# A change to a kernel

A Trainium2 kernel in raw Bass. Each change is traced through the code before it is run; then its result is given, and at the end why.

## The inputs

From the reference program:

~~~python
D_MODEL = 1024
BATCH = 1
SEQ = 256
DEPTH = 2
CHUNK = 64
Q_BLOCK = 128
HEAD_DIM = 64
FOX_HEADS = 12
FOX_WIDTH = FOX_HEADS * HEAD_DIM
DIFF_HEADS = 6
DIFF_QK_WIDTH = DIFF_HEADS * 2 * HEAD_DIM
DIFF_V_DIM = 2 * HEAD_DIM
DIFF_V_WIDTH = DIFF_HEADS * DIFF_V_DIM
MEM_HEADS = 4
MEM_WIDTH = MEM_HEADS * HEAD_DIM
MEM_TOKENS = 256
MIX_WIDTH = FOX_WIDTH + MEM_WIDTH
ROPE_THETA = 500000.0
ROT_DIM = HEAD_DIM // 4
D_FF = 256 * ((8 * D_MODEL // 3 + 255) // 256)
N_EXPERTS = 8
TOP_K = 2
EXPERT_FF = 7 * D_MODEL // 2
N_A = DEPTH // 2
N_B = DEPTH - N_A
N_DENSE = (DEPTH + 1) // 2
N_MOE = DEPTH // 2
EPS = 1e-5
MAX_START = 4096
kernel_name = "yoco_fox_diffattn_mem_moe_trunk"
_drawn_inputs = setup_inputs
def setup_inputs(seed: int = 0) -> dict:
    key = jax.random.key(seed)
    ks = jax.random.split(key, 26)
    f32 = jnp.float32
    def w(k, shape, fan_in):
        return jax.random.normal(k, shape, f32) * (fan_in ** -0.5)
    def gain(k, shape):
        return 1.0 + 0.02 * jax.random.normal(k, shape, f32)
    start = jax.random.randint(ks[2], (BATCH, 1), 0, MAX_START, dtype=jnp.int32)
    positions = start + jnp.arange(SEQ, dtype=jnp.int32)[None, :]
    a_cols = 3 * FOX_WIDTH + FOX_HEADS + MEM_WIDTH
    return {
        "x": jax.random.normal(ks[0], (BATCH, SEQ, D_MODEL), f32),
        "mem": jax.random.normal(ks[1], (BATCH, MEM_TOKENS, D_MODEL), f32),
        "positions": positions,
        "mix_norm_g": gain(ks[3], (DEPTH, D_MODEL)),
        "ffn_norm_g": gain(ks[4], (DEPTH, D_MODEL)),
        "mem_norm_g": gain(ks[5], (DEPTH, D_MODEL)),
        "w_mem_kv": w(ks[6], (DEPTH, D_MODEL, 2 * MEM_WIDTH), D_MODEL),
        "w_out": w(ks[7], (DEPTH, MIX_WIDTH, D_MODEL), MIX_WIDTH),
        "w_in_a": w(ks[8], (N_A, D_MODEL, a_cols), D_MODEL),
        "b_forget": 0.1 * jax.random.normal(ks[9], (N_A, FOX_HEADS), f32),
        "w_q_b": w(ks[10], (N_B, D_MODEL, DIFF_QK_WIDTH + MEM_WIDTH), D_MODEL),
        "lambda_q1": 0.1 * jax.random.normal(ks[11], (N_B, HEAD_DIM), f32),
        "lambda_k1": 0.1 * jax.random.normal(ks[12], (N_B, HEAD_DIM), f32),
        "lambda_q2": 0.1 * jax.random.normal(ks[13], (N_B, HEAD_DIM), f32),
        "lambda_k2": 0.1 * jax.random.normal(ks[14], (N_B, HEAD_DIM), f32),
        "subln_g": gain(ks[15], (N_B, DIFF_V_DIM)),
        "kv_norm_g": gain(ks[16], (D_MODEL,)),
        "w_kv_shared": w(ks[17], (D_MODEL, DIFF_QK_WIDTH + DIFF_V_WIDTH), D_MODEL),
        "w_gate_up_dense": w(ks[18], (N_DENSE, D_MODEL, 2 * D_FF), D_MODEL),
        "w_down_dense": w(ks[19], (N_DENSE, D_FF, D_MODEL), D_FF),
        "w_router": w(ks[20], (N_MOE, D_MODEL, N_EXPERTS), D_MODEL),
        "w_gate_up_moe": w(ks[21], (N_MOE, N_EXPERTS, D_MODEL, 2 * EXPERT_FF), D_MODEL),
        "w_down_moe": w(ks[22], (N_MOE, N_EXPERTS, EXPERT_FF, D_MODEL), EXPERT_FF),
        "final_norm_g": gain(ks[23], (D_MODEL,)),
    }
def setup_inputs(seed=0):
    import zlib
    import numpy as np
    out = dict(_drawn_inputs(seed))
    spreads = {}
    factors = {'mem_norm_g': 5.764,
     'subln_g': 18.918,
     'kv_norm_g': 2.936,
     'final_norm_g': 8.448,
     'ffn_norm_g': 3.191}
    for name, (base, spread) in spreads.items():
        noise = np.random.default_rng([zlib.crc32(name.encode()), seed]).standard_normal(out[name].shape)
        drawn = base * np.exp(spread * noise) if base else spread * noise
        out[name] = __import__('jax').numpy.asarray(drawn.astype(out[name].dtype))
    for name, factor in factors.items():
        out[name] = (out[name] * factor).astype(out[name].dtype)
    return out
~~~

## The kernel

This version passes the check below. Parts that the changes do not touch are left out, as marked.

~~~python
import math
from contextlib import ExitStack
import concourse.bass as bass
from concourse import mybir
import numpy as np
P = 128
F32, F32R, BF16 = mybir.dt.float32, mybir.dt.float32r, mybir.dt.bfloat16
I32, U32 = mybir.dt.int32, mybir.dt.uint32
ALU, ACT, AX = mybir.AluOpType, mybir.ActivationFunctionType, mybir.AxisListType
D, SEQ, MEM = 1024, 256, 256
KC = D // P
NT = SEQ // P
HD = 64
FOX_H, DIFF_H, MEM_H = 12, 6, 4
FOX_W, MEM_W = FOX_H * HD, MEM_H * HD
DV = 2 * HD
D_FF, N_EXP, E_FF = 2816, 8, 3584
ROT = 16
HALF = ROT // 2
# ... lines 20 to 24 left out
UNIT = 2048
RAW, SPLIT = 6, 3
AHEAD = 4
WIDE = 256
PROJ = ([("mk", 0), ("mv", 0), ("qm", 0)]
# ... lines 30 to 42 left out
EXTRAS = [U_MOE + MOE_UNITS * (N_EXP - 1) + pos for pos in (2, 8, 14, 20)]
# ... lines 44 to 54 left out
HEADS0 = [("mem", h) for h in range(MEM_H)] + [("fox", h) for h in range(FOX_H)]
# ... lines 56 to 65 left out
MEM_SPANS = ((0, 0, MEM), (1, MEM, 2 * MEM))
SELF_SPANS = ((1, 0, SEQ), (0, SEQ, SEQ + P))
def spans_of(kind):
    return MEM_SPANS if kind == "mem" else SELF_SPANS
# ... lines 70 to 131 left out
def build(nc, x, mem, positions, mix_norm_g, ffn_norm_g, mem_norm_g, w_mem_kv, w_out, w_in_a, b_forget, w_q_b,
          lambda_q1, lambda_k1, lambda_q2, lambda_k2, subln_g, kv_norm_g, w_kv_shared, w_gate_up_dense,
          w_down_dense, w_router, w_gate_up_moe, w_down_moe, final_norm_g, out):
    with ExitStack() as ctx:
        def sb(name, shape, dt=F32):
            return ctx.enter_context(nc.sbuf_tensor(name, shape, dt))
        def sem(name):
            return ctx.enter_context(nc.semaphore(name))
        raw = sb("raw", [P, RAW, UNIT])
        whi = sb("whi", [P, SPLIT, UNIT], F32R)
        wlo = sb("wlo", [P, SPLIT, UNIT], F32R)
        X = sb("X", [P, NT, D])
        hn = sb("hn", [P, NT, D])
        gain = sb("gain", [P, D])
        op_hi = [sb(f"op_hi{i}", [P, KC, SEQ], F32R) for i in range(2)]
        op_lo = [sb(f"op_lo{i}", [P, KC, SEQ], F32R) for i in range(2)]
        tok = sb("tok", [P, NT, D])
        attn = sb("attn", [P, len(EXTRAS) - 1, UNIT])
        def part(i, lo, hi, chunks):
            return attn[:, i, lo:hi].rearrange("p (c n) -> p c n", c=chunks)
        qT, kT, v = part(0, 0, 2 * FOX_W, 6), part(1, 0, 2 * FOX_W, 6), part(2, 0, 2 * FOX_W, NT)
        qmT = part(0, 2 * FOX_W, UNIT, 2)
        mkT = [sb("mkT0", [P, 2, MEM]), part(1, 2 * FOX_W, UNIT, 2)]
        mv = [sb("mv0", [P, 2, MEM_W]), part(2, 2 * FOX_W, UNIT, 2)]
        extra_slot = [attn[:, i, :] for i in range(len(EXTRAS) - 1)] + [tok[:].rearrange("p t d -> p (t d)")]
        gain_row = [gain[0:1, :], attn[0:1, 2, 0:D]]
        prob = [sb(f"prob{i}", [P, 512]) for i in range(AHEAD)]
# ... lines 159 to 162 left out
        gate_act, h2 = prob[0:2], probT[0:2]
        slot_oh = sb("slot_oh", [P, NT, P], F32R)
        slot_ohT = sb("slot_ohT", [P, SEQ], F32R)
        mix_gain = attn[:, 2, 0:D]
        small_T = prob[3][0:FOX_H, 0:SEQ]
        spare = [prob[0], prob[1], prob[2], probT[0]]
        y_last = prob[3]
        xT = [prob[1], prob[2], prob[3], probT[1]]
        spare6 = [prob[0], probT[0], prob[0], probT[0]]
        xg_hi, xg_lo = op_hi[1][:, :, 0:P], op_lo[1][:, :, 0:P]
        ye_hi, ye_lo = op_hi[1][:, :, P:2 * P], op_lo[1][:, :, P:2 * P]
        ident = sb("ident", [P, P])
        ident_bf = sb("ident_bf", [P, P], BF16)
        upper = sb("upper", [P, SEQ])
# ... lines 177 to 181 left out
        small_w = sb("small_w", [P, KC, FOX_H])
        small_hi = sb("small_hi", [P, KC, FOX_H], F32R)
        small_lo = sb("small_lo", [P, KC, FOX_H], F32R)
        router_w = sb("router_w", [P, KC, N_EXP])
        router_g = sb("router_g", [P, KC])
        b_f = sb("b_f", [P, FOX_H])
        subln = sb("subln", [P, DV])
        lam_v = attn[:, 1, 2 * FOX_W:2 * FOX_W + 4 * HD].rearrange("p (a n) -> p a n", a=4)
# ... lines 190 to 192 left out
        inv_f = sb("inv_f", [P, HALF])
        ang = sb("ang", [P, 3, NT, HALF])
        cosv = sb("cosv", [P, NT, HALF])
        sinv = sb("sinv", [P, NT, HALF])
        turn = sb("turn", [P, NT, HALF])
        rot = tok[:, :, FOX_W + DV:D].rearrange("p t (a h n) -> p a t h n", a=4, h=4)
        stat = sb("stat", [P, 8, 4, NT])
# ... lines 200 to 207 stand in the diff
        o_sq = tok[:, :, FOX_W:FOX_W + DV]
        o_ss = sb("o_ss", [P, 4, NT * DIFF_H])
        top = sb("top", [P, NT, 8])
        top_i = sb("top_i", [P, NT, 8], U32)
        top_f = sb("top_f", [P, NT, 8])
        gates = sb("gates", [P, NT, 4])
        oh = sb("oh", [P, 2, NT, N_EXP])
        comb = sb("comb", [P, NT, N_EXP])
        member = sb("member", [P, NT, N_EXP + 1])
        member_bf = sb("member_bf", [P, NT, N_EXP], BF16)
        rank = sb("rank", [P, NT, N_EXP + 1])
        iota8 = sb("iota8", [P, N_EXP])
        tok_f = sb("tok_f", [P, NT, 2])
        tok_id = sb("tok_id", [P, NT, 2], F32R)
# ... lines 222 to 227 stand in the diff
        known = sb("known", [P, 2, NT])
        share = sb("share", [P, 2, NT])
        back_of = sb("back_of", [P, 2, NT], I32)
        over = sb("over", [P, 2])
        over_i = sb("over_i", [P, 1], I32)
        bank = [ctx.enter_context(nc.psum_tensor(f"bank{i}", [P, 512], F32)) for i in range(8)]
# ... lines 234 to 247 left out
        consts = sem("consts")
        scale_ready, tok_ready = sem("scale_ready"), sem("tok_ready")
        router_in, router_ready = sem("router_in"), sem("router_ready")
        xT_act, xT_dve = sem("xT_act"), sem("xT_dve")
        ident_ready = sem("ident_ready")
        masks = sem("masks")
# ... lines 254 to 260 stand in the diff
        tr_ready = sem("tr_ready")
        fill_hi = sem("fill_hi")
        fill_lo = sem("fill_lo")
        proj_out = sem("proj_out")
        flT_ready, flT_out = sem("flT_ready"), sem("flT_out")
        fl_ready, fl_sum, fl_ln, logf_ready = sem("fl_ready"), sem("fl_sum"), sem("fl_ln"), sem("logf_ready")
        cum_ready, ncum_ready = sem("cum_ready"), sem("ncum_ready")
# ... lines 268 to 271 left out
        score_ready = sem("score_ready")
        rowmax = sem("rowmax")
        exp_done = sem("exp_done")
        prob_ready = sem("prob_ready")
        pT_ready = sem("pT_ready")
# ... lines 277 to 301 left out
        def rows(w):
            return w.rearrange("(k p) n -> p k n", p=P)
        mem_kv_v = [rows(w_mem_kv[i]) for i in range(2)]
        in_a_v, q_b_v, kv_v = rows(w_in_a[0]), rows(w_q_b[0]), rows(w_kv_shared)
        out_v = [rows(w_out[i]) for i in range(2)]
        gu_v, down_v = rows(w_gate_up_dense[0]), rows(w_down_dense[0])
        def proj_source(p):
# ... lines 309 to 313 left out
            if what in ("q", "k", "v"):
                c += FOX_W * "qkv".index(what)
                return in_a_v[:, :, c:c + WIDE]
            if what == "qm" and i == 0:
                return in_a_v[:, :, 3 * FOX_W + FOX_H:3 * FOX_W + FOX_H + MEM_W]
            if what == "qm":
                return q_b_v[:, :, FOX_W:FOX_W + MEM_W]
            if what == "rows":
# ... lines 322 to 343 left out
        def _(sp):
            def load(c, turns, src, shape):
# ... lines 346 to 354 left out
                sp.dma_start(dst, src).then_inc(landed, 16)
            for t in range(NT):
                sp.dma_start(tok[:, t, :], mem[0, P * t:P * (t + 1), :]).then_inc(mem_in[t], 16)
            for p in range(P_KV):
                load(unit_of(p), 0, proj_source(p), 2 if PROJ[p][0] == "rows" else KC)
                if p == 0:
                    sp.dma_start(X[:], x[0].rearrange("(t p) d -> p t d", p=P)).then_inc(x_in, 16)
            def ffn_load(kind, j, turns=0, moved=0):
                c = U_FFN + ffn_pos(kind, j)
                if kind == "D":
                    src = down_v[:, bass.ds(2 * (j + moved), 2), :]
# ... lines 366 to 378 left out
            def expert_loads(ps):
                def expert(e, extra=False):
# ... lines 381 to 384 left out
                    def go(kind, j):
                        for a in range(2):
                            c = base + moe_pos(kind, j, a)
                            if kind == "D":
                                src = dn_e[:, 4 * j + 2 * a:4 * j + 2 * a + 2, :]
                            else:
                                col = (E_FF if kind == "U" else 0) + 512 * j
                                src = gu_e[:, 4 * a:4 * a + 4, col:col + 512]
                            if extra == is_extra(c):
                                load(c, turns, src, 2 if kind == "D" else 4)
# ... lines 395 to 419 left out
        def _(pool):
            gains = [mem_norm_g[0], mix_norm_g[0], mem_norm_g[1], ffn_norm_g[0], kv_norm_g, mix_norm_g[1],
                     ffn_norm_g[1], final_norm_g]
            def load_gain(n, applied):
                pool.wait_ge(hn_ready, applied)
                g = gains[n].rearrange("(a d) -> a d", a=1)
                pool.dma_start(gain[:], g.to_broadcast([P, D])).then_inc(gain_in, 16)
            g = nc.gpsimd
            g.memset(ones_row, 1.0).then_inc(ones_ready, 1)
            g.memset(ident[:], 0.0).then_inc(masks, 1)
            g.memset(warm[:], 1.0).then_inc(masks, 1)
            pool.wait_ge(masks, 2)
            g.affine_select(out=ident[:], in_=ident[:], compare_op=ALU.not_equal, fill=1.0, base=0,
                            pattern=[[-1, P]], channel_multiplier=1).then_inc(ident_ready, 1)
            g.memset(upper[:], 1.0).then_inc(masks, 1)
            g.memset(ones_bf[:], 1.0).then_inc(masks, 1)
            g.memset(causal[:], 0.0).then_inc(masks, 1)
            g.memset(chunked[:], 0.0).then_inc(masks, 1)
            pool.wait_ge(masks, 6)
            g.affine_select(out=upper[:], in_=upper[:], compare_op=ALU.is_ge, fill=0.0, base=0,
                            pattern=[[1, SEQ]], channel_multiplier=-1).then_inc(masks, 1)
            g.affine_select(out=causal[:], in_=causal[:], compare_op=ALU.is_ge, fill=NEG, base=0,
                            pattern=[[-1, P]], channel_multiplier=1).then_inc(masks, 1)
            g.affine_select(out=chunked[:], in_=chunked[:], compare_op=ALU.is_ge, fill=NEG, base=-HD,
                            pattern=[[0, HD]], channel_multiplier=1).then_inc(masks, 1)
            pool.wait_ge(masks, 9)
            pool.wait_ge(ident_ready, 1)
            g.tensor_copy(ident_bf[:], ident[:]).then_inc(masks, 1)
            g.tensor_copy(upper_bf[:], upper[:, 0:P]).then_inc(masks, 1)
            g.iota(iota8[:], pattern=[[1, N_EXP]], base=0, channel_multiplier=0,
                   allow_small_or_imprecise_dtypes=True).then_inc(masks, 1)
            for i in range(HALF):
# ... lines 452 to 459 stand in the diff
                (b_f[:], b_forget[0:1, :].to_broadcast([P, FOX_H])),
                (subln[:], subln_g[0:1, :].to_broadcast([P, DV])),
                (pos_i[:], positions[0].rearrange("(t p) -> p t", p=P)),
            ] + [(lam_v[:, i, :], l[0:1, :].to_broadcast([P, HD]))
                 for i, l in enumerate((lambda_q1, lambda_k1, lambda_q2, lambda_k2))]
            assert len(smalls) == N_SMALL
            pool.wait_ge(raw_in[2], 16)
            pool.wait_ge(x_in, 16)
            with nc.allow_non_contiguous_dma("small columns"):
                for dst, src in smalls:
# ... lines 470 to 480 stand in the diff
                   allow_small_or_imprecise_dtypes=True).then_inc(slots_ready, 1)
            pool.wait_ge(pv_ready, N0)
            pool.dma_start(mix_gain, mix_norm_g[1:2, :].to_broadcast([P, D])).then_inc(mix_gain_in, 16)
            load_gain(4, 16)
            pool.wait_ge(mix_gain_in, 16)
            pool.wait_ge(gain_in, 16 * 2)
            for n, dst, g1 in ((4, hn, gain[:]), (5, tok, mix_gain)):
                for h in range(2):
                    cols = slice(512 * h, 512 * (h + 1))
                    pool.wait_ge(x_added, 3 + h)
                    g.tensor_tensor(dst[:, 1, cols], X[:, 1, cols], g1[:, cols], ALU.mult).then_inc(kv_gained, 1)
            pool.wait_ge(kv_gained, 4)
            load_gain(6, 22)
            pool.wait_ge(gain_in, 16 * 3)
            for t in range(NT):
                pool.wait_ge(x_out, 6 + 2 * t)
                g.tensor_tensor(hn[:, t, :], X[:, t, :], gain[:], ALU.mult).then_inc(hn_gained, 1)
            pool.wait_ge(hn_gained, NT)
            load_gain(7, 28)
# ... lines 500 to 518 left out
            for t in range(NT):
                pool.wait_ge(norm_ss, norm_count(7, t))
                g.tensor_tensor(hn[:, t, 512:D], X[:, t, 512:D], gain[:, 512:D], ALU.mult).then_inc(hn_gained, 1)
        @block.scalar
        def _(act):
            a = nc.scalar
            own = [0]
            def step(ins):
                own[0] += 1
                ins.then_inc(act_step, 1)
                act.wait_ge(act_step, own[0])
            def split_hi(c, turns=0):
                if is_extra(c):
                    src = extra_slot[EXTRAS.index(c)]
                    act.wait_ge(extra_in[EXTRAS.index(c)], 16)
                else:
                    r = ring(c)
                    src = raw[:, r % RAW, :]
# ... lines 537 to 539 left out
                a.copy(whi[:, c % SPLIT, :], src).then_inc(hi_ready, 1)
            def sqrt_table():
                a.activation(warm[:], warm[:], ACT.Sqrt)
            def square_piece(t, cols, i, dst=spare):
                return a.activation(dst[2 * t + i][:], X[:, t, cols], ACT.Square, accum_out=ss_part[:, t, i:i + 1])
# ... lines 545 to 547 left out
            def norm_squares(n, src, ready):
                if n:
                    act.wait_ge(tr_ready, 4 * n)
                for t in range(NT):
                    act.wait_ge(ready[min(t, len(ready) - 1)], 16)
                    a.activation(hn[:, t, :], src[:, t, :], ACT.Square,
                                 accum_out=stat[:, n, 0, t:t + 1]).then_inc(norm_ss, 1)
# ... lines 555 to 579 left out
            act.wait_ge(ident_ready, 1)
# ... lines 581 to 584 left out
            norm_squares(1, X, [x_in])
            split_until(3)
            norm_fill_hi(1)
            split_until(4)
            act.wait_ge(small_in, 16 * N_SMALL)
            a.copy(small_hi[:], small_w[:]).then_inc(small_hi_ready, 1)
# ... lines 591 to 603 stand in the diff
                act.wait_ge(pT_ready, s + 1)
                if s >= 2:
                    act.wait_ge(pv_ready, s - 1)
                a.copy(probT[s % 2][:, 0:w], bank[2][:, 0:w]).then_inc(pT_out, 1)
            def pair_hi0(pr):
                act.wait_ge(pv_ready, 2 * pr + 2)
                a.copy(op_hi[FILL_BUF[2]][:, pair_chunk(pr), :],
                       bank[3][:, 0:SEQ]).then_inc(fill_hi, 1)
# ... lines 612 to 616 left out
            step(a.activation(fg[:, 1], fg[:, 1], ACT.Exp))
            a.activation(fg[:, 1], fg[:, 1], ACT.Ln, bias=1.0).then_inc(fl_ln, 1)
            for s in range(N0 + 1):
# ... lines 620 to 628 left out
                if s == 10:
                    act.wait_ge(lam_ready, 1)
                    a.activation(lam[:, 2:4], lam[:, 0:2], ACT.Exp).then_inc(lam_exp, 1)
# ... lines 632 to 642 left out
            def exp1(g):
                act.wait_ge(rowmax, S1 + g + 1)
                act.wait_ge(pT_ready, R1 + (head_of(g - AHEAD) + 1 if g >= AHEAD else 0))
                pr, b = prob[g % AHEAD], bank[g % 2]
                for t, c0, c1 in spans_of(SETS1[g][0]):
                    ins = a.activation(pr[:, c0:c1], b[:, c0:c1], ACT.Exp, bias=negm[:, S1 + g, t:t + 1],
                                       accum_out=rsum[:, S1 + g, t:t + 1])
                ins.then_inc(exp_done, 1)
            def copy1(i):
                w = 512 if HEADS1[i][0] == "mem" else 384
                act.wait_ge(pT_ready, R1 + i + 1)
# ... lines 654 to 656 left out
            def mem_pair_hi(pr):
                act.wait_ge(pv_ready, R1 + 2 * pr + 2)
                a.copy(y1(op_hi, 6 + pr), bank[3][:, 0:SEQ]).then_inc(fill_hi, 1)
            def head_squares(h):
# ... lines 661 to 663 left out
                for t in range(NT):
                    i = 4 * (h // 2) + 2 * t + h % 2
                    ins = a.activation(o_sq[:, t, :], tok[:, t, DV * h:DV * (h + 1)], ACT.Square,
                                       accum_out=o_ss[:, 0, i:i + 1])
# ... lines 668 to 713 left out
            for n in (4, 5):
# ... lines 715 to 717 left out
                a.activation(dst[:, 1, :], dst[:, 1, :], ACT.Copy, scale=stat[:, 4, 3, 1:2]).then_inc(hn_ready, 2)
# ... lines 719 to 754 left out
            def scale_rows(t):
                act.wait_ge(hn_gained, t + 1)
                act.wait_ge(scale_ready, t + 1)
                a.activation(hn[:, t, :], hn[:, t, :], ACT.Copy, scale=stat[:, 6, 3, t:t + 1]).then_inc(hn_ready, 2)
            def gate_exps():
                act.wait_ge(top_ready, 1)
                a.activation(gates[:, :, 1], gates[:, :, 0], ACT.Exp).then_inc(gate_exp, 1)
# ... lines 762 to 772 left out
            def experts_act(ps):
# ... lines 774 to 796 left out
                def one_hot_T(e):
                    act.wait_ge(tb_ready, tb + turn * e + tb_count(ps, "oneT"))
                    a.copy(slot_ohT[:], bank[tb_bank(ps, "oneT")][:, 0:SEQ]).then_inc(ohT_out, 1)
# ... lines 800 to 870 left out
            for t in range(NT):
                act.wait_ge(last_scale, t + 1)
                act.wait_ge(hn_gained, NT + t + 1)
                a.activation(hn[:, t, 512:D], hn[:, t, 512:D], ACT.Copy,
                             scale=stat[:, 7, 3, t:t + 1]).then_inc(hn_done, 1)
        @block.vector
        def _(dve):
            d = nc.vector
            own = [0]
            def step(ins):
                own[0] += 1
                ins.then_inc(dve_step, 1)
                dve.wait_ge(dve_step, own[0])
            def split_lo(c, turns=0):
                dve.wait_ge(hi_ready, c + RAW * turns + 1)
                src = extra_slot[EXTRAS.index(c)] if is_extra(c) else raw[:, ring(c) % RAW, :]
                d.tensor_tensor(wlo[:, c % SPLIT, :], src, whi[:, c % SPLIT, :].bitcast(F32),
                                ALU.subtract).then_inc(lo_ready, 1)
# ... lines 889 to 892 left out
            def norm_mean(n, t, parts=0):
# ... lines 894 to 896 left out
                d.tensor_scalar(stat[:, n, 1, t:t + 1], stat[:, n, 0, t:t + 1], 1.0 / D, EPS, ALU.mult,
                                ALU.add).then_inc(norm_var, 1)
# ... lines 899 to 924 left out
            def sum_norm(n, banks, ready, counts, done):
                for q in range(4):
# ... lines 927 to 930 left out
                    d.tensor_tensor(X[:, t, cols], X[:, t, cols], bank[banks + q][:], ALU.add).then_inc(done, 1)
# ... lines 932 to 938 left out
            def norm_fill_lo(n, parts=range(4)):
                f = NORM_FILL[n]
                hi, lo = op_hi[FILL_BUF[f]], op_lo[FILL_BUF[f]]
                for g in parts:
                    t, h = g // 2, g % 2
                    dve.wait_ge(fill_hi, int(FILL[f]) - 3 + g)
                    d.tensor_tensor(lo[:, 4 * h:4 * h + 4, t * P:(t + 1) * P],
                                    bank[g][:].rearrange("p (c n) -> p c n", c=4),
                                    hi[:, 4 * h:4 * h + 4, t * P:(t + 1) * P].bitcast(F32),
                                    ALU.subtract).then_inc(fill_lo, 1)
# ... lines 949 to 973 left out
            norm_dve(1, X)
# ... lines 975 to 980 left out
            d.tensor_tensor(small_lo[:], small_w[:], small_hi[:].bitcast(F32), ALU.subtract).then_inc(small_lo_ready, 1)
            split_until(5)
            def lambda_dots():
# ... lines 984 to 986 left out
                d.tensor_reduce(lam[:, 0:2], lam4[:, :, 0, :], AX.X, ALU.add).then_inc(lam_ready, 1)
                d.tensor_scalar(subln[:], subln[:], 1.0 - LAM_INIT, None, ALU.mult)
            def forget_sums():
                dve.wait_ge(fl_ready, 1)
                for t in range(NT):
                    ins = d.tensor_tensor(fg[:, 0, t, :], bank[7][:, FOX_H * t:FOX_H * (t + 1)], b_f[:], ALU.add)
# ... lines 993 to 995 left out
            def forget_logs():
                dve.wait_ge(fl_ln, 1)
                dve.wait_ge(fl_sum, 1)
                d.scalar_tensor_tensor(out=fg[:, 2], in0=fg[:, 0], scalar=0.0, in1=fg[:, 1], op0=ALU.min,
                                       op1=ALU.subtract).then_inc(logf_ready, 1)
            def lambda_value():
                dve.wait_ge(lam_exp, 1)
                step(d.tensor_tensor(lam[:, 4:5], lam[:, 3:4], lam[:, 2:3], ALU.subtract))
                step(d.tensor_scalar(lam[:, 5:6], lam[:, 4:5], LAM_INIT, None, ALU.subtract))
# ... lines 1005 to 1012 left out
            def angles(w):
                two_pi = 2 * math.pi
                c1 = 6.28125
                c2 = float(np.float32(np.float64(two_pi - c1) * 2 ** 20 // 1 / 2 ** 20))
                c3 = float(np.float32(two_pi - c1 - c2))
                magic = float(3 * 2 ** 22)
                step(d.tensor_scalar(turn[:], ang[:, 0], 1.0 / two_pi, 0.25 * (w - 1), ALU.mult, ALU.add))
                step(d.tensor_scalar(turn[:], turn[:], magic, None, ALU.add))
                step(d.tensor_scalar(turn[:], turn[:], magic, None, ALU.subtract))
                prev = ang[:, 0]
                for c in (c1, c2, c3):
                    step(d.scalar_tensor_tensor(out=ang[:, w], in0=turn[:], scalar=-c, in1=prev, op0=ALU.mult,
                                                op1=ALU.add))
                    prev = ang[:, w]
                if w == 2:
                    step(d.tensor_scalar(ang[:, w], ang[:, w], math.pi / 2, None, ALU.add))
                ins = d.tensor_scalar(ang[:, w], ang[:, w], 3.1415925, -3.1415925, ALU.min, ALU.max)
                if w == 2:
# ... lines 1031 to 1048 stand in the diff
                step(d.reciprocal(rinv[:, s, :], rsum[:, s, :]))
                pr = prob[s % 3]
                for t, c0, c1 in spans_of(HEADS0[s][0]):
                    ins = d.tensor_scalar(pr[:, c0:c1], pr[:, c0:c1], rinv[:, s, t:t + 1], None, ALU.mult)
                ins.then_inc(prob_ready, 1)
            def pair_lo0(pr):
                c = pair_chunk(pr)
                dve.wait_ge(fill_hi, int(FILL[1]) + pr + 1)
                d.tensor_tensor(op_lo[FILL_BUF[2]][:, c, :], bank[3][:, 0:SEQ],
                                op_hi[FILL_BUF[2]][:, c, :].bitcast(F32), ALU.subtract).then_inc(fill_lo, 1)
# ... lines 1059 to 1074 stand in the diff
            split_until(7)
            normalise0(0)
            take(P_A)
            for s in range(N0 + 1):
                for u in ended_in(s):
                    if PROJ[u][0] != "rows":
# ... lines 1081 to 1106 left out
                if s == 11:
                    lambda_value()
                    dve.wait_ge(router_in, 32)
                    d.tensor_tensor(router_w[:], router_w[:], router_g[:].unsqueeze(2).to_broadcast([P, KC, N_EXP]),
# ... lines 1111 to 1119 left out
            def max1(g):
                dve.wait_ge(score_ready, S1 + g + 1)
                b = bank[g % 2]
                for t, c0, c1 in spans_of(SETS1[g][0]):
                    ins = d.tensor_reduce(negm[:, S1 + g, t:t + 1], b[:, c0:c1], AX.X, ALU.max, negate=True)
                ins.then_inc(rowmax, 1)
            def normalise1(i):
                kind, _ = HEADS1[i]
# ... lines 1128 to 1130 left out
                if kind == "diff":
                    step(d.reciprocal(rinv[:, g - 1:g + 1, :], rsum[:, g - 1:g + 1, :]))
                    p1, p2 = prob[(s - 1) % AHEAD], prob[s % AHEAD]
                    d.tensor_scalar(rinv[:, g, :], rinv[:, g, :], neg_lam, None, ALU.mult)
                    for t, c0, c1 in SELF_SPANS:
                        ins = d.tensor_scalar(p1[:, c0:c1], p1[:, c0:c1], rinv[:, g - 1, t:t + 1], None, ALU.mult)
# ... lines 1137 to 1149 left out
            def applied_dve(i):
                kind, h = HEADS1[i]
                if kind == "diff":
                    dve.wait_ge(pv_ready, R1 + i + 1)
                    d.tensor_copy(o4[:, :, h, :],
                                  bank[3][:, 0:SEQ].rearrange("p (t n) -> p t n", t=NT)).then_inc(o_out, 1)
                elif h % 2:
                    c = 6 + h // 2
                    dve.wait_ge(fill_hi, int(FILL[5]) + h // 2 + 1)
                    d.tensor_tensor(y1(op_lo, c), bank[3][:, 0:SEQ], y1(op_hi, c).bitcast(F32),
                                    ALU.subtract).then_inc(fill_lo, 1)
            def head_var(pr):
                dve.wait_ge(o_squared, 2 * pr + 2)
                d.tensor_scalar(o_ss[:, 1, 4 * pr:4 * pr + 4], o_ss[:, 0, 4 * pr:4 * pr + 4], 1.0 / DV, EPS, ALU.mult,
                                ALU.add).then_inc(o_var, 1)
# ... lines 1165 to 1174 left out
            def head_pair_lo(pr):
                dve.wait_ge(fill_hi, int(FILL[5]) + 3 + pr)
                d.tensor_tensor(op_lo[KV_BUF][:, 2 * pr:2 * pr + 2, :],
                                bank[OT_BANK[pr]][:].rearrange("p (c n) -> p c n", c=2),
                                op_hi[KV_BUF][:, 2 * pr:2 * pr + 2, :].bitcast(F32), ALU.subtract).then_inc(fill_lo, 1)
            def tile_fill_lo(n, t):
                hi, lo = op_hi[FILL_BUF1[n - 4]], op_lo[FILL_BUF1[n - 4]]
                for h in range(2):
                    dve.wait_ge(fill_hi, int(FILL[4]) + 4 * t + 2 * (n - 4) + h + 1)
                    d.tensor_tensor(lo[:, 4 * h:4 * h + 4, t * P:(t + 1) * P],
                                    bank[TR_BANK1[n - 4][t] + h][:].rearrange("p (c n) -> p c n", c=4),
                                    hi[:, 4 * h:4 * h + 4, t * P:(t + 1) * P].bitcast(F32),
                                    ALU.subtract).then_inc(fill_lo, 1)
            def add_tile(q):
                t, cols = q // 2, slice(512 * (q % 2), 512 * (q % 2 + 1))
                dve.wait_ge(*[(acc_ready, 4), (acc_ready, 5), (acc_ready, 6), (unit_used, U_KV)][q])
                d.tensor_tensor(X[:, t, cols], X[:, t, cols], bank[q][:], ALU.add).then_inc(x_added, 1)
            def rotate(p, count):
# ... lines 1193 to 1202 left out
                d.tensor_tensor(x2, rot[:, 2], rot[:, 3], ALU.add).then_inc(rot_ready, 1)
# ... lines 1204 to 1220 left out
            def ffn_h2_lo(j, moved=0):
                dve.wait_ge(h2_hi, j + 1 + moved)
                d.tensor_tensor(h2T_lo[j % 2][:], h2[j % 2][:], h2T_hi[j % 2][:].bitcast(F32),
                                ALU.subtract).then_inc(h2_lo, 1)
# ... lines 1225 to 1307 left out
            def add_rows(q):
                t, cols = q // 2, slice(512 * (q % 2), 512 * (q % 2 + 1))
                dve.wait_ge(*[(acc_ready, 7), (acc_ready, 8), (acc_ready, 9), (unit_used, U_MOE)][q])
                d.tensor_tensor(X[:, t, cols], X[:, t, cols], bank[4 + q][:], ALU.add).then_inc(x_out, 1)
# ... lines 1312 to 1338 left out
            d.tensor_tensor(member_bf[:], oh[:, 0], oh[:, 1], ALU.add).then_inc(member_ready, 1)
# ... lines 1340 to 1386 left out
            def experts_dve(ps):
# ... lines 1388 to 1399 left out
                def halves(use, count, hi, lo, ready, done):
                    for i in range(2):
                        dve.wait_ge(ready, count + i + 1)
                        b = bank[tb_bank(ps, f"gather{i}")] if use == "gather" else bank[i]
                        d.tensor_tensor(lo[:, 4 * i:4 * i + 4, :], b[:].rearrange("p (c n) -> p c n", c=4),
                                        hi[:, 4 * i:4 * i + 4, :].bitcast(F32), ALU.subtract).then_inc(done, 1)
                def output_lo(e):
                    halves("output", 2 * (yb + e) - 2, ye_hi, ye_lo, ye_hi_ready, ye_lo_ready)
                def add_back(e, i):
# ... lines 1409 to 1413 left out
                    d.scalar_tensor_tensor(out=X[:, t, cols], in0=bank[tb_bank(ps, f"back{i}")][:],
                                           scalar=comb[:, t, bass.ds(e - 1, 1)], in1=X[:, t, cols],
                                           op0=ALU.mult, op1=ALU.add).then_inc(x_added, 1)
                def add_stored(i, t):
                    dve.wait_ge(back_in, 16 * NT * (i + 1))
                    dve.wait_ge(x_added, 4 + NT * i)
                    d.scalar_tensor_tensor(out=X[:, t, :], in0=hn[:, t, :], scalar=share[:, i, t:t + 1],
                                           in1=X[:, t, :], op0=ALU.mult, op1=ALU.add).then_inc(x_added, 1)
                def expert(e, turns, first=False, final=False):
# ... lines 1423 to 1426 left out
                    def evac_T(j):
                        dve.wait_ge(h2_hi, hb + MOE_STEPS * e + j + 1)
                        d.tensor_tensor(h2T_lo[j % 2][:], bank[tb_bank(ps, f"T{j}")][:], h2T_hi[j % 2][:].bitcast(F32),
                                        ALU.subtract).then_inc(h2_lo, 1)
# ... lines 1431 to 1511 left out
            def close():
                dve.wait_ge(ye_hi_ready, 1)
                d.tensor_tensor(ye_lo[:, 0:4, :], bank[0][:].rearrange("p (c n) -> p c n", c=4),
                                ye_hi[:, 0:4, :].bitcast(F32), ALU.subtract).then_inc(ye_lo_ready, 1)
# ... lines 1516 to 1534 left out
        def _(pe):
# ... lines 1536 to 1571 left out
            def project(p, parts=(0, 1)):
                what, _ = PROJ[p]
# ... lines 1574 to 1601 left out
            def out_rows(p, parts=(0, 1), between=None):
                _, i = PROJ[p]
# ... lines 1604 to 1634 left out
            def small_product(dst, f, lo_col, hi_col):
                hi, lo = op_hi[FILL_BUF[f]], op_lo[FILL_BUF[f]]
                return product(dst[0:hi_col - lo_col, 0:SEQ],
                               [((small_hi[:, k, lo_col:hi_col], small_lo[:, k, lo_col:hi_col]),
                                 (hi[:, k, :], lo[:, k, :])) for k in range(KC)])
            def small_transposes(dst, n):
                for t in range(NT):
                    last = m.transpose(dst[:, n * t:n * (t + 1)], small_T[0:n, P * t:P * (t + 1)], ident[0:n, 0:n])
                return last
            def mem_scores(c, mk):
                for t in range(NT):
                    for i in range(2):
# ... lines 1647 to 1649 left out
                        if t == NT - 1:
                            mm.then_inc(score_ready, 1)
            def self_scores(c):
                for t, c0, c1 in SELF_SPANS:
                    for i in range(2):
                        rows_i = slice(HD * i, HD * (i + 1))
                        m.matmul(bank[i][:, c0:c1], qT[rows_i, c, P * t:P * (t + 1)], kT[rows_i, c, 0:c1 - c0],
# ... lines 1657 to 1669 stand in the diff
                if kind == "mem":
# ... lines 1671 to 1678 stand in the diff
            def transposes0(s):
                kind, _ = HEADS0[s]
                pe.wait_ge(prob_ready, s + 1)
                if s:
                    pe.wait_ge(pT_out, s)
                for i in range(4 if kind == "mem" else 3):
                    j = block_of(kind, i)
                    tr = m.transpose(bank[2][:, P * j:P * (j + 1)], prob[s % 3][:, P * i:P * (i + 1)], ident[:])
                tr.then_inc(pT_ready, 1)
            def values0_pair(s):
                kind, h = HEADS0[s]
                pr = s // 2
                pe.wait_ge(pT_out, s + 2)
                if kind == "fox" and h % 4 == 0:
# ... lines 1693 to 1696 left out
                val = v if kind == "fox" else mv[0]
                for k in range(2):
                    for i in range(2):
                        rows_i = slice(HD * i, HD * (i + 1))
                        cols = slice(HD * (h + i), HD * (h + i + 1))
                        q0 = P if kind == "fox" and k == 1 else 0
                        mm = m.matmul(b[rows_i, q0:SEQ], val[:, k, cols], probT[i][:, SEQ * k:SEQ * k + SEQ - q0],
# ... lines 1704 to 1706 left out
            def score1_pair(g):
# ... lines 1708 to 1715 left out
                if kind == "mem":
                    return mem_scores(c, mkT[1])
                self_scores(c)
                for i in range(2):
                    m.matmul(bank[i][:, P:SEQ + P].rearrange("p (t n) -> p t n", t=NT)[:, :, HD:P], ident_bf[:],
                             chunked[:].unsqueeze(1).to_broadcast([P, NT, HD]), start=False,
                             stop=True).then_inc(score_ready, 1)
            def transposes1(i):
                kind, _ = HEADS1[i]
# ... lines 1725 to 1729 left out
                src = prob[(last_set(i) - (kind == "diff")) % AHEAD]
                for c in range(4 if kind == "mem" else 3):
                    j = block_of(kind, c)
                    tr = m.transpose(bank[2][:, P * j:P * (j + 1)], src[:, P * c:P * (c + 1)], ident[:])
                tr.then_inc(pT_ready, 1)
# ... lines 1735 to 1765 left out
            def heads_T(j):
                src = head_cols(PROJ.index((("kd", "qd")[j % 2], j // 2)))
# ... lines 1768 to 1770 left out
                head_transposes(bank[7], lambda t, c: src[:, t, P * c:P * (c + 1)]).then_inc(qk_tr, 1)
# ... lines 1772 to 1777 left out
            def tile_transposes(n, t):
                src = (hn, tok)[n - 4]
# ... lines 1780 to 1786 left out
            def forget_cum():
# ... lines 1788 to 1791 left out
                m.matmul(b[0:FOX_H, SEQ + P:2 * SEQ], fg[:, 2, 1, :], upper[:, 0:P], start=False,
                         stop=True).then_inc(cum_ready, 1)
# ... lines 1794 to 1800 left out
            pe.wait_ge(ident_ready, 1)
# ... lines 1802 to 1809 left out
            small_product(bank[7], 1, 0, FOX_H).then_inc(flT_ready, 1)
# ... lines 1811 to 1813 left out
            small_transposes(bank[7], FOX_H).then_inc(fl_ready, 1)
# ... lines 1815 to 2152 left out
~~~

## The check

Each version is built for the chip and then run in the instruction-level simulator with its race detector on. The run must end, and the outputs must be finite and agree with the reference within bounds. A version can fail by a data race, a semaphore race, a deadlock, NaN or inf, wrong values, a read of memory that it has not written, or a refusal by the build. The simulator fills memory that was never written with NaN and refuses most reads of bytes that still belong to an earlier tile.

## Change 1, to the kernel above

~~~diff
--- before.py
+++ after.py
@@ -200,8 +200,8 @@
         ss_part = sb("ss_part", [P, NT, 4])
         warm = sb("warm", [P, 1])
         fg = sb("fg", [P, 3, NT, FOX_H])
-        ncum = sb("ncum", [P, SEQ + P], F32R)
-        pick = sb("pick", [P, FOX_H], F32R)
+        ncum = sb("ncum", [FOX_H, SEQ])
+        decay = [prob[3][:].rearrange("p (i n) -> p i n", i=2), part(2, 2 * FOX_W, UNIT, 2)]
         negm = sb("negm", [P, 32, NT])
         rsum = sb("rsum", [P, 32, NT])
         rinv = sb("rinv", [P, 32, NT])
@@ -222,6 +222,7 @@
         row_of = sb("row_of", [P, 1], I32)
         hn_rows = nc.dram_tensor("hn_rows", (SEQ, D), F32).ap()
         xg_rows, ye_rows = hn[:, 0, :], hn[:, 1, :]
+        cum_rows = nc.dram_tensor("cum_rows", (FOX_H, SEQ), F32).ap()
         y_rows = nc.dram_tensor("y_rows", ((N_EXP - 1) * P, D), F32).ap()
         place = sb("place", [P, 2, NT, N_EXP])
         slot_of = sb("slot_of", [P, 2, NT])
@@ -254,7 +255,7 @@
         small_hi_ready, small_lo_ready = sem("small_hi_ready"), sem("small_lo_ready")
         norm_ss, norm_var, norm_std = sem("norm_ss"), sem("norm_var"), sem("norm_std")
         o_var, o_std = sem("o_var"), sem("o_std")
-        pick_ready = sem("pick_ready")
+        cum_out, decay_in = sem("cum_out"), [sem(f"decay_in{i}") for i in range(2)]
         acc_ready = sem("acc_ready")
         x_out = sem("x_out")
         hn_ready = sem("hn_ready")
@@ -452,8 +453,7 @@
                 f = float(np.float32(THETA) ** np.float32(-(np.float32(i) * np.float32(2.0) / np.float32(ROT))))
                 g.memset(inv_f[:, i:i + 1], f).then_inc(masks, 1)
             g.memset(member[:, :, N_EXP:N_EXP + 1], 0.0).then_inc(masks, 1)
-            g.memset(ncum[:].bitcast(F32), 0.0).then_inc(masks, 1)
-            pool.wait_ge(masks, 14 + HALF)
+            pool.wait_ge(masks, 13 + HALF)
             g.memset(rank[:, :, N_EXP:N_EXP + 1], 0.0).then_inc(consts, 1)
             smalls = [
                 (small_w[:], in_a_v[:, :, 3 * FOX_W:3 * FOX_W + FOX_H]),
@@ -470,11 +470,22 @@
                     pool.dma_start(dst, src).then_inc(small_in, 16)
             pool.wait_ge(gain_out, 2)
             pool.dma_start(gain[:], mem_norm_g[1:2, :].to_broadcast([P, D])).then_inc(mem_gain_in, 16)
-            load_gain(3, 12)
+            def load_decay(pr):
+                if pr >= 2:
+                    pool.wait_ge(rowmax, MEM_H + 2 * pr - 2)
+                pool.dma_start(decay[pr % 2], cum_rows[2 * pr:2 * pr + 2, :].rearrange("(a i) n -> a i n", a=1)
+                               .to_broadcast([P, 2, SEQ])).then_inc(decay_in[pr % 2], 16)
+            pool.wait_ge(ncum_ready, 1)
+            pool.dma_start(cum_rows, ncum[:]).then_inc(cum_out, 16)
+            pool.wait_ge(cum_out, 16)
+            load_decay(0)
+            load_decay(1)
             with nc.allow_non_contiguous_dma("small columns"):
                 pool.dma_start(router_w[:], rows(w_router[0])).then_inc(router_in, 16)
                 pool.dma_start(router_g[:], ffn_norm_g[1].rearrange("(k p) -> p k", p=P)).then_inc(router_in, 16)
-            pool.wait_ge(cum_ready, 1)
+            for pr in range(2, FOX_H // 2):
+                load_decay(pr)
+            load_gain(3, 12)
             g.iota(slot_no[:], pattern=[[1, SEQ]], base=1, channel_multiplier=0,
                    allow_small_or_imprecise_dtypes=True).then_inc(slots_ready, 1)
             g.iota(tok_f[:], pattern=[[P, NT], [0, 2]], base=0, channel_multiplier=1,
@@ -591,13 +602,15 @@
             a.activation(warm[:], warm[:], ACT.Exp)
             split_until(5)
             def exp0(s):
+                kind, _ = HEADS0[s]
                 act.wait_ge(rowmax, s + 1)
-                if s >= 3:
+                if kind == "mem" and s >= 3:
                     act.wait_ge(pT_ready, s - 2)
-                pr, b = prob[s % 3], bank[s % 2]
-                for t, c0, c1 in spans_of(HEADS0[s][0]):
-                    ins = a.activation(pr[:, c0:c1], b[:, c0:c1], ACT.Exp, bias=negm[:, s, t:t + 1],
-                                       accum_out=rsum[:, s, t:t + 1])
+                pr = prob[s % 3]
+                src = bank[s % 2] if kind == "mem" else pr
+                for t, c0, c1 in spans_of(kind):
+                    ins = a.activation(pr[:, c0:c1], src[:, c0:c1], ACT.Exp, bias=negm[:, s, t:t + 1],
+                                       scale=1.0 if kind == "mem" else -1.0, accum_out=rsum[:, s, t:t + 1])
                 ins.then_inc(exp_done, 1)
             def copy0(s):
                 w = 512 if HEADS0[s][0] == "mem" else 384
@@ -1031,18 +1044,26 @@
                     ins.then_inc(ang_ready, 1)
                 else:
                     step(ins)
-            dve.wait_ge(ident_ready, 1)
-            d.tensor_tensor(pick[:], ident[:, 0:FOX_H], ident[:, 32:32 + FOX_H], ALU.add).then_inc(pick_ready, 1)
             take(1)
             take(P_QM)
             split_until(6)
             dve.wait_ge(flT_ready, 1)
             d.tensor_copy(small_T, bank[7][0:FOX_H, 0:SEQ]).then_inc(flT_out, 1)
             def max0(s):
-                dve.wait_ge(score_ready, s + 1)
+                kind, h = HEADS0[s]
                 b = bank[s % 2]
-                for t, c0, c1 in spans_of(HEADS0[s][0]):
-                    ins = d.tensor_reduce(negm[:, s, t:t + 1], b[:, c0:c1], AX.X, ALU.max, negate=True)
+                if kind == "mem":
+                    dve.wait_ge(score_ready, s + 1)
+                    for t, c0, c1 in MEM_SPANS:
+                        ins = d.tensor_reduce(negm[:, s, t:t + 1], b[:, c0:c1], AX.X, ALU.max, negate=True)
+                else:
+                    dve.wait_ge(decay_in[h // 2 % 2], 16 * (h // 4 + 1))
+                    dve.wait_ge(pT_ready, s - 2)
+                    dve.wait_ge(score_ready, s + 1)
+                    rows = decay[h // 2 % 2]
+                    for t, c0, c1 in SELF_SPANS:
+                        ins = d.tensor_tensor_reduce(prob[s % 3][:, c0:c1], b[:, c0:c1], rows[:, h % 2, 0:c1 - c0],
+                                                     -1.0, 3.0e38, ALU.add, ALU.min, negm[:, s, t:t + 1])
                 ins.then_inc(rowmax, 1)
             def normalise0(s):
                 dve.wait_ge(exp_done, s + 1)
@@ -1059,16 +1080,7 @@
             def decay_rows():
                 dve.wait_ge(cum_ready, 1)
                 dve.wait_ge(consts, 1)
-                cum = bank[7][0:FOX_H, SEQ:2 * SEQ]
-                spans = ((cum, 0, SEQ), (cum[:, 0:P], SEQ, SEQ + P))
-                for src, c0, c1 in spans:
-                    ins = d.tensor_scalar(ncum[0:FOX_H, c0:c1], src, -1.0, None, ALU.mult)
-                step(ins)
-                for src, c0, c1 in spans:
-                    ins = d.scalar_tensor_tensor(out=ncum[32:32 + FOX_H, c0:c1], in0=src, scalar=-1.0,
-                                                 in1=ncum[0:FOX_H, c0:c1].bitcast(F32), op0=ALU.mult,
-                                                 op1=ALU.subtract)
-                ins.then_inc(ncum_ready, 1)
+                d.tensor_scalar(ncum[:], bank[7][0:FOX_H, SEQ:2 * SEQ], -1.0, None, ALU.mult).then_inc(ncum_ready, 1)
             max0(0)
             max0(1)
             forget_sums()
@@ -1657,13 +1669,12 @@
                                  start=c0 == 0, stop=False)
             def score0_pair(s):
                 kind, h = HEADS0[s]
-                if s >= 2:
+                if s > MEM_H:
+                    pe.wait_ge(rowmax, s)
+                elif s:
                     pe.wait_ge(exp_done, s)
                 if s == 0:
                     pe.wait_ge(proj_out, takes(P_QM))
-                if kind == "fox" and h == 0:
-                    pe.wait_ge(ncum_ready, 1)
-                    pe.wait_ge(pick_ready, 1)
                 if kind == "fox" and h % 4 == 0:
                     pe.wait_ge(proj_out, takes(P_A + 3 * (h // 4) + 1))
                 c = h // 2
@@ -1671,8 +1682,6 @@
                     return mem_scores(c, mkT[0])
                 self_scores(c)
                 for i in range(2):
-                    m.matmul(bank[i][:, 0:SEQ + P], pick[:, h + i:h + i + 1].to_broadcast([P, P]), ncum[:],
-                             start=False, stop=False)
                     m.matmul(bank[i][:, P:SEQ + P].rearrange("p (t n) -> p t n", t=NT), ident_bf[:],
                              causal[:].unsqueeze(1).to_broadcast([P, NT, P]), start=False,
                              stop=True).then_inc(score_ready, 1)
~~~

### Trace

1. Hunks in order.
   - `ncum` becomes [12, 256] F32 and `pick` goes. `decay` is two [P, 2, 256] views: `prob[3]`, and attn slot 2 columns 1536 to 2047.
   - DRAM `cum_rows` (12, 256) is added.
   - `pick_ready` becomes `cum_out` and `decay_in[0..1]`.
   - The `ncum` memset goes, and the `masks` wait drops to 13 + HALF.
   - Pool gains the DRAM write and six `load_decay` calls. `load_gain(3, 12)` moves later, and the `cum_ready` wait becomes one on `ncum_ready`.
   - `exp0` reads `prob` for fox, with scale -1.
   - `max0` uses `tensor_tensor_reduce` for fox. `decay_rows` is one instruction.
   - `score0_pair` waits on `rowmax` when s > 4, loses the `ncum_ready` and `pick_ready` waits, and loses one matmul.

2. `masks` count. Two memsets, four memsets and three selects give 9; `ident_bf`, `upper_bf` and `iota8` give 12; HALF memsets and `member` give 13 + HALF. The new constant matches. Other waits on `masks` in omitted lines cannot be checked.

3. Arithmetic. Before, the bank held qk + causal - cum[k], and `negm` was minus its maximum. Now the bank holds qk + causal, and `rows` holds -cum[k] from `d.tensor_scalar(ncum[:], ..., -1.0, None, ALU.mult)`. With op0 add and scale -1.0, `prob` = -(score - cum[k]). The min, starting at 3.0e38, is minus the maximum. `exp0` gives exp(-prob + negm) = exp(logit - max), the same function. This takes the scale as applied after op0, the only reading in which the later signs agree; the builder's definition is not printed. Span t=1 is columns 0:256 with keys 0:256; t=0 is 256:384 with `rows[:, h % 2, 0:128]`. Both widths agree.

4. Operand rules. The new DVE instruction has one PSUM input (`b`) and one SBUF input (`rows`). The Trainium skill's PSUM page permits at most one PSUM tensor input, so this is legal. Only one tensor input is in SBUF, so the hang rule about two differing quadrants does not apply. The output is SBUF fp32. `exp0` reads and writes the same `prob` columns at the same positions. `ncum` is read from partitions 0 to 11, and all of its 256 columns are written from `bank[7][0:FOX_H, SEQ:2 * SEQ]`, so no byte sent to DRAM is unwritten.

5. Accumulation without the `pick` matmul. `self_scores` starts with columns 0:256 and `start=c0 == 0`, which clears the bank's bits. Columns 256:384 then overwrite because their bits are clear. The causal matmul adds over 128:384. Every read column 0:384 is written. Columns 0:128 see no `stop`; the skill states that `last_mm` has no observable effect, so their values are complete.

6. Does `prob[s % 3]` get overwritten early? `max0(4)` writes `prob[1]`, last used by set 1. It waits `pT_ready` 2, meaning sets 0 and 1 are transposed. `max0(10)` waits 8, set 7 transposed, same buffer 1. `max0(15)` waits 13, set 12 transposed, buffer 0. Fox `exp0` waits `rowmax` s + 1, which carries that order. Mem set 3 keeps its `pT_ready` 1 wait. This closes.

7. Is bank s % 2 free for new scores? Pair 2 waits `exp_done` 2 and pair 4 waits `exp_done` 4, after the ACT reads of mem sets. Pair 6 waits `rowmax` 6: sets 4 and 5 are out of the banks, and ACT no longer reads banks for fox. Pair 14 waits 14. Both old readers are covered in every case.

8. Decay buffers and counts. Pairs 0 and 1 load at once. `load_decay(2)` waits `rowmax` 4+4-2 = 6, so sets 4 and 5 (pair 0) are read. Pair 3 waits 8; pair 5 waits 12, sets 10 and 11 (pair 3) read. On the reader side h=0 waits `decay_in[0]` 16, h=4 waits 32, h=8 waits 48; h=2, 6 and 10 wait 16, 32 and 48 on `decay_in[1]`. Each semaphore never has two DMAs in flight, because a second load follows a DVE reader that waited for the first in full. The DRAM read follows `pool.wait_ge(cum_out, 16)`, the full completion count the DMA page requires.

9. Who else owns `prob[3]`? `small_T` is there, read by PE in `small_transposes`. That leads to `fl_ready`, the forget chain, `cum_ready`, `ncum_ready`, then the Pool DMA, so the overwrite is ordered. In the second attention, `exp1(3)` writes `prob[3]` after `rowmax` S1 + 4, later than every phase-0 `max0` on the in-order DVE queue.

10. Who else owns attn slot 2 columns 1536 to 2047? `mv[1]` is exactly that view. `v` ends at column 1536. Could `mv[1]` be evacuated while decay rows are live? PROJ's order is omitted, but the fill counts say something. `pair_lo0(pr)` waits `fill_hi` at `int(FILL[1]) + pr + 1`, and all the fox and mem pairs, 0 to 7, count consecutively after fills 0 and 1 on one semaphore. `small_product(bank[7], 1, ...)` shows fill 1 is the x norm. The layer-1 memory fill also counts on `fill_hi` (through `NORM_FILL`), so it falls after pair 7. The `mv[1]` projection needs that fill, and pair 7 needs `pv_ready` 16, later than `max0(15)`. The overlap is closed in time. `lam_v` is in slot 1 and does not touch.

11. Deadlock? `max0(4)` needs `decay_in`, which needs Pool past `ncum_ready`, which needs `decay_rows` earlier on DVE. Before the change PE waited `ncum_ready` before pair 4, so `decay_rows` had to precede `max0(4)` on DVE already. Pool's waits ahead of it (`raw_in[2]`, `x_in`, `gain_out` 2) come from early work. `max0(s)` needs `transposes0(s - 3)`, which needs `normalise0(s - 3)`. The DVE loop body is omitted, but `normalise0(0)` stands before the loop and old `exp0(s)` already needed `pT_ready` s - 2, while `normalise0(s)` follows it. A schedule with `max0` three or more sets ahead of `normalise0` would be needed to hang; `max0(0)`, `max0(1)` then `normalise0(0)` shows a lead of two. The wait at s == 11 for `router_in` 32 is served by DMAs issued before `load_decay(2)`. The later `load_gain(3, 12)` is held until `rowmax` 12, long before the first FFN norm can begin.

12. What did the removed PE waits carry? `ncum_ready` followed `consts`, which covered `causal` and `ident_bf`. Another chain remains: Pool waits `masks` 13 + HALF before issuing `smalls`, ACT waits `small_in` before `small_hi`, and PE's `small_product` reads `small_hi` before attention. So the constants are ordered. The wait also held PE writes to bank 7 behind the `decay_rows` read. Now PE meets that order at the latest at pair 6, through `rowmax` 6, which follows `decay_in` and so `ncum_ready`. Between pairs 4 and 6, PE also waits on `prob_ready` from DVE. Whether bank 7 is rewritten in that window lies in omitted lines.

13. The late Pool `iota` into `slot_no` formerly followed `cum_ready`; it now follows `ncum_ready`, which implies it. The removed DVE `ident_ready` wait served only `pick` in the printed code. SBUF use shrinks.

14. Weighing. No certain fault appears. The riskiest new access is the DMA of decay rows into the `mv[1]` bytes, closed by the consecutive `fill_hi` counts in `pair_lo0`. Next is the bank 7 window of step 12, with `rowmax` 6 as its last bound. The forecast is that the version ends and agrees with the reference.

Verdict before the run: it passes the check (chance of passing: 82 in 100).

### Result

The version passed the check. It also gave the right result on a Trainium2 chip.

## Why change 1 passed

A near version failed with a semaphore race:

~~~text
SemaphoreRace: DVE (I-3488) waits for semaphore $143 decay_in >= 16, which can be met by Pool (I-1297) (incremented it to 16) and also by Pool (I-1298) (incremented it to 32): on hardware the wait may pass after either.
~~~

From that version to this one:

~~~diff
--- before.py
+++ after.py
@@ -256,5 +256,5 @@
         norm_ss, norm_var, norm_std = sem("norm_ss"), sem("norm_var"), sem("norm_std")
         o_var, o_std = sem("o_var"), sem("o_std")
-        cum_out, decay_in = sem("cum_out"), sem("decay_in")
+        cum_out, decay_in = sem("cum_out"), [sem(f"decay_in{i}") for i in range(2)]
         acc_ready = sem("acc_ready")
         x_out = sem("x_out")
@@ -475,5 +475,5 @@
                     pool.wait_ge(rowmax, MEM_H + 2 * pr - 2)
                 pool.dma_start(decay[pr % 2], cum_rows[2 * pr:2 * pr + 2, :].rearrange("(a i) n -> a i n", a=1)
-                               .to_broadcast([P, 2, SEQ])).then_inc(decay_in, 16)
+                               .to_broadcast([P, 2, SEQ])).then_inc(decay_in[pr % 2], 16)
             pool.wait_ge(ncum_ready, 1)
             pool.dma_start(cum_rows, ncum[:]).then_inc(cum_out, 16)
@@ -1058,5 +1058,5 @@
                         ins = d.tensor_reduce(negm[:, s, t:t + 1], b[:, c0:c1], AX.X, ALU.max, negate=True)
                 else:
-                    dve.wait_ge(decay_in, 16 * (h // 2 + 1))
+                    dve.wait_ge(decay_in[h // 2 % 2], 16 * (h // 4 + 1))
                     dve.wait_ge(pT_ready, s - 2)
                     dve.wait_ge(score_ready, s + 1)
~~~

The tightest place is the opening pair of loads. Pool issues `load_decay(0)` and `load_decay(1)` with no wait between them, so both DMAs can be in flight. In the near version both incremented one `decay_in`, and the first fox `max0` waited for 16. The message names that wait (DVE I-3488) and two Pool increments, I-1297 to 16 and I-1298 to 32; these are the two opening loads, since only `load_decay` increments `decay_in` and its first two calls bring it to 16 and 32.

The rule comes from the message and from the DMA page of the Trainium skill: each DMA issued from Pool posts sixteen separate completions, and two DMAs in flight on one semaphore can fill each other's count. A count of 16 would then not show that `prob[3]` holds all of pair 0's rows.

Here `.then_inc(decay_in[pr % 2], 16)` gives each buffer its own semaphore, and the reader waits `16 * (h // 4 + 1)`: 16, 32, 48 on each. The next load on one semaphore follows `pool.wait_ge(rowmax, MEM_H + 2 * pr - 2)`, which is 6 for pair 2 and 12 for pair 5. By then the DVE reader of that buffer has waited for the previous full count. So one semaphore has at most one load in flight, and the same wait protects the rows from being overwritten while they are read.

The trace in hindsight. The forecast was right. Step 8 decided it: it recounts the waits on both semaphores and finds "Each semaphore never has two DMAs in flight", the property the near version lacked. Step 14 ranks the `mv[1]` overlap as riskiest, where the near run points at the completion counts.



Step 10 rested on the unprinted fill order and PROJ list, step 11 on the unprinted DVE loop, step 12 on unprinted bank 7 uses, and step 3 on an assumed meaning of the scale in `tensor_tensor_reduce`. The pass settles the scale and the absence of a deadlock, and no race was reported on the `mv[1]` bytes or bank 7. The correct chip result agrees, without by itself proving those orders.

To carry over. When a change feeds double buffers by DMA, check whether two loads can be in flight on one semaphore. If so, a cumulative wait for the first load's count does not prove that load landed; look for one semaphore per buffer and a wait on the reader before that semaphore's next load.
